# A change to a kernel

A Trainium2 kernel in raw Bass. Each change is traced through the code before it is run; then its result is given, and at the end why.

## The inputs

From the reference program:

~~~python
D_MODEL = 1024
BATCH = 1
SEQ = 512
DEPTH = 1
DEC_BATCH = 8
DEC_SEQ = 4
PAST_LEN = 4096
PAGE_SIZE = 128
H_RET = 4
DK_RET = D_MODEL // H_RET
DV_RET = 2 * DK_RET
D_RET_QK = H_RET * DK_RET
D_RET_V = H_RET * DV_RET
RET_CHUNK = 128
ROPE_BASE = 10000.0
GN_EPS = 1e-5
D_RNN = 1536
RNN_BLOCK = 128
N_RNN_BLOCKS = D_RNN // RNN_BLOCK
CONV_W = 4
LRU_C = 8.0
D_FF = -(-8 * D_MODEL // (3 * 256)) * 256
RMS_EPS = 1e-6
IN_WIDTHS = (D_RET_QK, D_RET_QK, D_RET_V, D_RET_V, D_RNN, D_RNN)
N_IN = sum(IN_WIDTHS)
SPLITS = tuple(int(s) for s in np.cumsum(IN_WIDTHS)[:-1])
kernel_name = "retnet_rglru_parallel_gated_decoder_step"
~~~

The reference program's inputs, by name, type and shape:

~~~text
x_prompt: float32 [1, 512, 1024]
x_sample: float32 [8, 4, 1024]
state_ret: float32 [1, 8, 4, 256, 512]
state_rnn_h: float32 [1, 8, 1536]
state_rnn_conv: float32 [1, 8, 3, 1536]
c_prompt: float32 [1, 1024]
c_sample: float32 [8, 1024]
w_ada: float32 [1, 1024, 6144]
b_ada: float32 [1, 6144]
norm_pre_mix: float32 [1, 1024]
norm_post_mix: float32 [1, 1024]
norm_pre_ffn: float32 [1, 1024]
norm_post_ffn: float32 [1, 1024]
w_in: float32 [1, 1024, 9216]
ret_gn_w: float32 [1, 2048]
w_br_ret: float32 [1, 2048, 1024]
conv_w: float32 [1, 4, 1536]
conv_b: float32 [1, 1536]
w_rg_a: float32 [1, 12, 128, 128]
b_rg_a: float32 [1, 1536]
w_rg_x: float32 [1, 12, 128, 128]
b_rg_x: float32 [1, 1536]
lru_param: float32 [1, 1536]
w_br_rnn: float32 [1, 1536, 1024]
w_mgate: float32 [1, 1024, 2048]
b_mgate: float32 [1, 2048]
w_out: float32 [1, 1024, 1024]
w_ffn_in: float32 [1, 1024, 5632]
w_ffn_out: float32 [1, 2816, 1024]
~~~

## The kernel

This version passes the check below. Parts that the changes do not touch are left out, as marked.

~~~python
from contextlib import ExitStack
import math
import numpy as np
import concourse.bass as bass
from concourse import mybir
ALU = mybir.AluOpType
ACT = mybir.ActivationFunctionType
F32 = mybir.dt.float32
F32R = mybir.dt.float32r
P = 128
D = 1024
KD = D // P
SEQ = 512
NB = 8
TS = 4
NS = NB * TS
T = SEQ + NS
HALF = T // 2
NSEQ = 1 + NB
PAST = 4096
H = 4
DK = 256
DV = 512
DR = 1536
# ... lines 25 to 28 left out
ET = DV // P
# ... lines 30 to 32 left out
VEC = {}
# ... lines 34 to 37 left out
    VEC[_name] = (_at, _n)
    _at += _n
NVEC = _at
CON = {}
# ... lines 42 to 47 left out
RAW = 2
STATES = 3
ADA_RING = 3
# ... lines 51 to 62 stand in the diff
    def __init__(self):
        self.slabs = []
        self.slab = {}
        self.tile = {}
        self.place = []
        self.kinds = {}
# ... lines 69 to 72 left out
        self.tile_end = {}
        self.bank = {}
        self.uses = [0] * 8
        self.pair = {}
        self.pair_uses = [0] * 4
# ... lines 78 to 85 stand in the diff
        if kind != "early":
            self.ringed.append(len(self.slabs))
        self.slabs.append((key, cols))
    def step(self, slab_key, tile_key=None):
        self.steps += 1
        if slab_key is not None:
            self.slab_end[self.slab[slab_key]] = self.steps
        if tile_key is not None:
            self.tile_end[tile_key] = self.steps
# ... lines 95 to 99 left out
        for side, key in enumerate(keys):
# ... lines 101 to 107 left out
        self.bank[key] = (b, self.uses[b])
        self.uses[b] += 1
    def use_pair(self, key, p):
        self.pair[key] = (p, self.pair_uses[p])
        self.pair_uses[p] += 1
# ... lines 113 to 116 left out
    after = {("v", 0): [], ("v", 1): ["tv0"], ("v", 2): ["tv1"], ("v", 3): ["tv2"], ("k", 0): ["tv3", "tvs"],
             ("q", 0): ["tk"]}
# ... lines 119 to 131 left out
        tiles += [("br", m) for m in range(KD)]
    return tiles + [("g", e) for e in range(ET)]
# ... lines 134 to 141 stand in the diff
    return (n - 2, n - 1) if n and n % 2 == 0 else ()
def recurrences_at(n):
# ... lines 144 to 148 left out
def make_plan():
    pl = Plan()
    ring = [0]
# ... lines 152 to 164 stand in the diff
        pl.add_tile(("br", h, m))
        pl.step(("br", h, m // 2, "w"), ("br", h, m))
# ... lines 167 to 172 left out
    def unit(h, name):
# ... lines 174 to 191 left out
        elif name[0] == "b":
            for d in range(2):
                bank(("sn", h, int(name[1]), d))
        elif name == "os":
# ... lines 196 to 204 stand in the diff
            pl.use_pair(("r", n - 1), 2)
            pl.use_pair(("i", n - 1), 3)
        pl.whole(("gr", n), 1, [KD])
# ... lines 208 to 210 left out
    pl.use_pair(("i", NR - 1), 3)
    for m in range(KD):
        pl.add_tile(("bn", m))
# ... lines 214 to 221 stand in the diff
            if name == "br":
                br_tile(h - 1, i)
# ... lines 224 to 249 left out
    for key in (("post", 0), ("pre2", 0), ("post", 1), ("pre2", 1)):
# ... lines 251 to 261 left out
    last = ("fo", KD - 1)
# ... lines 263 to 266 left out
    for i in range(len(FO_PARTS)):
        pl.step((*last, "w", i), (*last, 1))
    for half in range(2):
        bank(("post2", half))
# ... lines 271 to 278 stand in the diff
        return w["w_gb"][key[1]]
    if kind == "bn":
        return w["w_brnn"][key[1], key[3]]
    if kind in "qkvg":
# ... lines 283 to 289 left out
    if kind in ("fg", "fu"):
# ... lines 291 to 293 left out
def hybrid_layer_kernel(nc, w, out):
    pl = make_plan()
    def val(table, key):
        at, n = table[key]
        return slice(at, at + n)
    with ExitStack() as top:
        def sem(name):
            return top.enter_context(nc.semaphore(name))
        def sb(ctx, name, shape, dt=F32):
            return ctx.enter_context(nc.sbuf_tensor(name, shape, dt))
        ps = top.enter_context(nc.psum_tensor("ps", [P, 8, 512], F32))
        h_hi = sb(top, "h_hi", [P, KD, T], F32R)
        h_lo = sb(top, "h_lo", [P, KD, T], F32R)
        raw = sb(top, "raw", [P, RAW, COLS])
        w_hi = sb(top, "w_hi", [P, RING, COLS], F32R)
        w_lo = sb(top, "w_lo", [P, RING, COLS], F32R)
# ... lines 310 to 316 stand in the diff
        eps_rms = sb(top, "eps_rms", [P, 1])
# ... lines 318 to 337 stand in the diff
        y_hi = sb(rnn, "y_hi", [P, NR, T], F32R)
        y_lo = sb(rnn, "y_lo", [P, NR, T], F32R)
        xp = sb(rnn, "xp", [P, 2, 3 + SEQ])
# ... lines 341 to 401 left out
        a_lo = sb(ffn, "a_lo", [P, NF, T], F32R)
# ... lines 403 to 409 stand in the diff
        cosin_in, dec_in, xres_in = sem("cosin_in"), sem("dec_in"), sem("xres_in")
# ... lines 411 to 415 left out
        hi_ready, lo_ready = sem("hi_ready"), sem("lo_ready")
        multiplied = sem("multiplied")
# ... lines 418 to 420 left out
        pair_full = {b: sem(f"pair_full{b}") for b in (2, 3)}
# ... lines 422 to 428 stand in the diff
        rs_ready, x_scaled = sem("rs_ready"), sem("x_scaled")
# ... lines 430 to 433 left out
        sig_c, lru_e = sem("sig_c"), sem("lru_e")
# ... lines 435 to 445 left out
        def vcol(name, i, n=1):
            a = VEC[name][0] + i
            return vec[:, a:a + n]
        def ccol(name, i=0, n=None, rows=P):
            a, k = CON[name]
            n = k if n is None else n
            return con[0:rows, a + i:a + i + n]
# ... lines 453 to 466 left out
        def parts_of(i):
            kind, n = pl.place[i]
            if kind == "early":
                return early_hi[:, n, :], early_lo[:, n, :], None
            r = pl.ringed.index(i)
            return w_hi[:, r % RING, :], w_lo[:, r % RING, :], pl.ringed[r - RING] if r >= RING else None
        def samples(ap):
            return ap[:, SEQ:T].rearrange("p (b t) -> p b t", t=TS)
        def wait_tile(eng, key):
            eng.wait_ge(multiplied, pl.tile_end[key])
        def took(key):
            return taken[pl.tile[key] % 2], pl.tile[key] // 2 + 1
        def wait_took(eng, key):
            eng.wait_ge(*took(key))
        def wait_full(eng, key):
            b, u = pl.bank[key]
            eng.wait_ge(bank_full[b], u + 1)
# ... lines 484 to 486 left out
        def wait_freed(eng, key):
            eng.wait_ge(*freed(key))
        def wait_pair(eng, key):
            p, u = pl.pair[key]
            eng.wait_ge(pair_full[p], u + 1)
        def pair_freed(key):
            p, u = pl.pair[key]
            return pair_free[p], u + 1
        def states_stored(eng):
            for i in range(STATES):
                eng.wait_ge(s_stored[i], 16 * len(range(i, H * NB, STATES)))
            for i in range(2):
                eng.wait_ge(f_stored[i], 16 * H)
# ... lines 500 to 503 left out
        def raw_slab(i):
# ... lines 505 to 520 stand in the diff
        def rnn_memory_free(eng):
# ... lines 522 to 528 stand in the diff
            def done(self, ins, signal=None, value=None, wait=True):
                signal = self.step if signal is None else signal
# ... lines 531 to 533 left out
                if wait:
                    self.eng.wait_ge(signal, value)
# ... lines 536 to 542 stand in the diff
                    key, cols = pl.slabs[i]
                    place, loaded, _, last = raw_slab(i)
                    if last is not None:
                        sp.wait_ge(lo_ready, last + 1)
                    sp.dma_start(place[:, 0:cols], slab_source(w, key)).then_inc(loaded, 16)
                    nxt[0] += 1
            def load_x(i):
                sp.dma_start(x_in[:, 2 * i:2 * i + 2, :], w["x"][:, 2 * i:2 * i + 2, :]).then_inc(x_loaded[i], 16)
            sp.dma_start(con[:], w["con"]).then_inc(con_in, 16)
            load_x(0)
# ... lines 553 to 567 stand in the diff
            load_to(pl.slab[("v", 0, 1, "w", 0)])
            rnn_memory_free(sp)
            sp.dma_start(cosin[:], w["cosin"]).then_inc(cosin_in, 16)
            for h in range(H):
                load_to(pl.slab[("k", h, 0, "w", 0)])
                if h:
                    wait_freed(sp, ("sc", h - 1, JT - 1))
                sp.dma_start(dec[:], w["dec"][h]).then_inc(dec_in, 16)
            load_to(pl.slab[("wo", KD - 2 * EARLY, "w", 0)])
            sp.wait_ge(mix_ready, KD)
            states_stored(sp)
            sp.dma_start(xr_[:], w["x"]).then_inc(xres_in, 16)
            load_to(len(pl.slabs) - 1)
            for half in range(2):
                for k in range(KD):
                    sp.wait_ge(y_done, KD * half + k + 1)
                    sp.dma_start(out["y"][:, k, cols_of(half)], xr_[:, k, cols_of(half)]).then_inc(stored, 16)
            sp.wait_ge(stored, 16 * (1 + 2 * KD))
        @block.tensor
        def _(pe):
# ... lines 588 to 605 left out
            def project(key, parts, hi, lo, ready=None, base=0, after=None, before_last=None, before_tile=None):
                claim(key)
                k, total = 0, sum(parts)
                for i, n in enumerate(parts):
                    s = pl.slab[(*key, "w", i)]
                    pe.wait_ge(lo_ready, s + 1)
# ... lines 612 to 619 left out
                    mm.then_inc(multiplied, 1)
# ... lines 621 to 624 left out
            def take_bank(key):
# ... lines 626 to 628 left out
                return ps[:, b, :], bank_full[b]
            def take_pair(key):
                p, u = pl.pair[key]
# ... lines 632 to 666 stand in the diff
                    take_bank(("pre2", half))
                dst, full = ps[:, pl.bank[("pre2", half)][0], :], bank_full[pl.bank[("pre2", half)][0]]
                for k in ks:
                    pe.wait_ge(xsq_ready, KD * half + k + 1)
                    mm = nc.tensor.matmul(dst[:, 0:HALF], ccol("ones"), x1_sq[:, k, :], start=k == 0, stop=k == KD - 1)
                if k == KD - 1:
                    mm.then_inc(full, 1)
            def total_half(name, half, value):
                pe.wait_ge(norm_summed, value)
                dst, full = take_bank((name, half))
                nc.tensor.matmul(dst[:, 0:HALF], ccol("ones"), rsn[:, cols_of(half)], start=True,
                                 stop=True).then_inc(full, 1)
            pe.wait_ge(con_in, 16)
            for k in range(KD):
                pe.wait_ge(sq_ready, k + 1)
                for half in range(2):
                    mm = nc.tensor.matmul(ps[:, 6 + half, 0:HALF], ccol("ones"),
                                          sq_in[:, k, half * HALF:(half + 1) * HALF],
# ... lines 685 to 698 stand in the diff
                pe.wait_ge(xc_ready, n + 1)
                for g, name in enumerate(("r", "i")):
                    dst, full = take_pair((name, n))
                    for half in range(2):
# ... lines 703 to 715 stand in the diff
                if n == NR - 1:
                    recurrent_gates(n)
                for m in GATE_TILES.get(n, ()):
# ... lines 719 to 731 stand in the diff
                s = pl.slab[("br", h, m // 2, "w")]
                pe.wait_ge(lo_ready, s + 1)
# ... lines 734 to 738 left out
                mm.then_inc(multiplied, 1)
            def total(keys, src, ready, value):
                pe.wait_ge(ready, value)
                for half, key in enumerate(keys):
                    dst, full = take_bank(key)
                    nc.tensor.matmul(dst[:, 0:HALF], ccol("ones"), src[:, half * HALF:(half + 1) * HALF],
                                     start=True, stop=True).then_inc(full, 1)
# ... lines 746 to 749 left out
            def turn_v(h, e):
                wait_took(pe, ("v", h, e))
                dst, full = take_bank(("tv", h, e))
                for j in range(JT):
                    mm = nc.tensor.transpose(dst[:, j * P:(j + 1) * P], vf[:, e % 2, j * P:(j + 1) * P], ccol("ident"))
                mm.then_inc(full, 1)
            def turn_samples(key, src, n):
                dst, full = take_bank(key)
                for d in range(n):
                    mm = nc.tensor.transpose(dst[0:3 * NS, d * P:(d + 1) * P], src[:, d, :], ccol("ident"))
                mm.then_inc(full, 1)
            def turn_k(h):
                pe.wait_ge(k_ready, h + 1)
                for half in range(2):
                    dst, full = take_bank(("tk", h, half))
# ... lines 765 to 769 left out
                    mm.then_inc(full, 1)
                pe.wait_ge(k3_ready, h + 1)
                turn_samples(("tks", h), k3, 2)
            def score(h):
                pe.wait_ge(q_ready, h + 1)
                for j in range(JT):
                    dst, full = take_bank(("sc", h, j))
# ... lines 777 to 780 left out
                dst, full = take_bank(("scs", h))
# ... lines 782 to 785 left out
            def outputs(h, tiles):
# ... lines 787 to 790 left out
                for o in tiles:
                    dst, full = take_bank(("o", h, o))
                    for j in range(JT):
                        mm = nc.tensor.matmul(dst[:, j * P:SEQ], v_tok[:, j, o * P:(o + 1) * P],
                                              scores(j), start=j == 0, stop=j == JT - 1,
                                              skip_group_check=True)
                    mm.then_inc(full, 1)
            def final_state(h):
                for half in range(2):
                    wait_freed(pe, ("tk", h, half))
                for d in range(2):
                    dst, full = take_bank(("fs", h, d))
# ... lines 803 to 806 left out
            def sample(h, b):
# ... lines 808 to 814 left out
                at = 2 * NS * b
                for d in range(2):
# ... lines 817 to 819 left out
                    mm = nc.tensor.matmul(ps[0:NS, 7, :], q_st[:, d, at:at + NS], s_lo[:, e], start=False, stop=False,
                                          skip_group_check=True)
# ... lines 822 to 825 left out
                for d in range(2):
                    dst, full = take_bank(("sn", h, b, d))
# ... lines 828 to 830 left out
            def within_samples(h):
                wait_freed(pe, ("scs", h))
                wait_freed(pe, ("tvs", h))
                nc.tensor.matmul(ps[0:NS, 7, :], pms[:, :], v_raw[0:NS, :], start=False, stop=True,
                                 skip_group_check=True).then_inc(bank_full[7], 1)
            def turn_outputs(h):
                wait_freed(pe, ("os7", h))
                dst, full = take_bank(("os", h))
# ... lines 839 to 922 left out
            last = ("fo", KD - 1)
# ... lines 924 to 939 left out
        def _(act):
            own = Own(act, act_step)
            do = own.done
            nxt = [0]
            A = nc.scalar.activation
            def split_to(s):
                while nxt[0] <= s and nxt[0] < len(pl.slabs):
                    i = nxt[0]
                    cols = pl.slabs[i][1]
                    src, loaded, value, _ = raw_slab(i)
                    act.wait_ge(loaded, value)
                    hi, _, last = parts_of(i)
                    if last is not None:
                        act.wait_ge(multiplied, pl.slab_end[last])
                    A(hi[:, 0:cols], src[:, 0:cols], ACT.Copy).then_inc(hi_ready, 1)
                    nxt[0] += 1
            def ahead(key, part=0):
                split_to(pl.slab[(*key, "w", part)] + AHEAD)
            def evacuate(key, dst, func=ACT.Copy, **kw):
                wait_tile(act, key)
                do(A(halves(dst), out_tile(key), func, **kw), *took(key), wait=False)
            def hi_of_first(part):
                act.wait_ge(samples_ready, part + 1)
                for k in range(part * KD // 2, (part + 1) * KD // 2):
                    if k % 2:
                        x = x_in[:, k, 0:SEQ]
                        do(A(x, x, ACT.Identity, scale=scale1[:, k, 0:1], bias=mod[:, k, 0:1]))
                    else:
                        act.wait_ge(modulated, k // 2 + 1)
                    do(A(h_hi[:, k, :], x_in[:, k, :], ACT.Copy), h_hi_ready, wait=False)
# ... lines 970 to 974 left out
            def square_input(i):
                act.wait_ge(x_loaded[i], 16)
                for k in (2 * i, 2 * i + 1):
# ... lines 978 to 984 stand in the diff
                square_input(i)
            split_to(RING - 1)
            act.wait_ge(sq_used, 1)
# ... lines 988 to 1002 stand in the diff
                    act.wait_ge(ix_ready, n - 1)
# ... lines 1004 to 1012 left out
                do(A(u, rr[:, n % 2, :], ACT.Tanh, scale=c4[:, n:n + 1]), u_ready)
            def roots(tiles):
                for n in tiles:
# ... lines 1016 to 1028 stand in the diff
                if n >= 2:
                    act.wait_ge(xc_ready, n - 1)
# ... lines 1031 to 1033 left out
                wait_tile(act, ("xr", n))
                t = out_tile(("xr", n))
                do(A(halves(xc[:, n % 2, :]), t, ACT.Identity, scale=vcol("conv_w", 4 * n + 3), bias=vcol("conv_b", n)),
                   wait=False)
                do(A(xp[:, n % 2, 3:3 + HALF], t[:, 0, :], ACT.Copy), wait=False)
                do(A(xp[:, n % 2, 3 + HALF:3 + SEQ], t[:, 1, 0:SEQ - HALF], ACT.Copy), wait=False)
                do(A(xs[:, n % 2, :, 3:3 + TS], t[:, 1, SEQ - HALF:HALF].rearrange("p (b t) -> p b t", t=TS),
                     ACT.Copy), *took(("xr", n)), wait=False)
# ... lines 1042 to 1047 left out
                wait_tile(act, ("gr", n))
                do(A(halves(gelu[:, n % 3, :]), out_tile(("gr", n)), ACT.Gelu_apprx_tanh), *took(("gr", n)), wait=False)
# ... lines 1050 to 1052 left out
                for m in GATE_TILES.get(n, ()):
                    ahead(("gb", m))
# ... lines 1055 to 1061 stand in the diff
                wait_full(act, ("scs", h))
                act.wait_ge(qc_ready, h + 1)
                for k in range(ET):
                    do(A(square_of(k), oo[:, k, :], ACT.Square), o_squared, wait=False)
            def turned(key, dst, src, **kw):
                wait_full(act, key)
                do(A(dst, src, ACT.Copy, **kw), *freed(key), wait=False)
# ... lines 1069 to 1087 left out
            def unit(h, name):
# ... lines 1089 to 1095 left out
                elif name == "tk":
# ... lines 1097 to 1099 left out
                    for half in range(2):
                        wait_full(act, ("tk", h, half))
                        do(A(k_tok[:, 2 * half, :], spare(("tk", h, half))[:, 0:DK], ACT.Copy,
                             scale=ccol("kdec", 2 * half * H + h, 1)), wait=False)
# ... lines 1104 to 1241 left out
        def _(dve):
# ... lines 1243 to 1245 left out
            nxt = [0]
            def split_to(s):
                while nxt[0] <= s and nxt[0] < len(pl.slabs):
                    i = nxt[0]
                    cols = pl.slabs[i][1]
                    dve.wait_ge(hi_ready, i + 1)
                    hi, lo, _ = parts_of(i)
                    V.tensor_tensor(lo[:, 0:cols], raw_slab(i)[0][:, 0:cols], hi[:, 0:cols].bitcast(F32),
                                    ALU.subtract).then_inc(lo_ready, 1)
                    nxt[0] += 1
# ... lines 1256 to 1262 left out
            def for_samples(vals):
                return vals[:, :, 1:NSEQ].unsqueeze(3).to_broadcast([P, KD, NB, TS])
# ... lines 1265 to 1305 stand in the diff
                for vals, op in ((scale1, ALU.mult), (shift1, ALU.add)):
                    v = vals[:, ks, 1:NSEQ].unsqueeze(3).to_broadcast([P, KD // 2, NB, TS])
                    do(V.tensor_tensor(x, x, v, op), *((samples_ready, part + 1) if vals is shift1 else (None, None)))
                for k in range(ks.start, ks.stop + 1):
                    if k < ks.stop and k % 2 == 0:
                        x = x_in[:, k, 0:SEQ]
                        do(V.tensor_scalar(x, x, scale1[:, k, 0:1], shift1[:, k, 0:1], ALU.mult, ALU.add), modulated,
                           wait=False)
# ... lines 1314 to 1320 stand in the diff
                dve.wait_ge(hist_ready, n + 1)
                c, cs = xc[:, n % 2, 0:SEQ], samples(xc[:, n % 2, :])
# ... lines 1323 to 1337 left out
            def recur(n):
# ... lines 1339 to 1347 left out
                    dve.wait_ge(last_saved, n)
                do(V.tensor_tensor_scan(hs[:], u, bb[:], 0.0, ALU.mult, ALU.add), scanned)
# ... lines 1350 to 1358 stand in the diff
                ahead(("gr", n))
                for i in recurrences_at(n):
# ... lines 1361 to 1368 left out
            for m in range(KD):
                split_to(pl.slab[("bn", m, "w", 1)] + AHEAD)
                wait_took(dve, ("gb", m))
                wait_tile(dve, ("bn", m))
# ... lines 1373 to 1382 stand in the diff
            def rope(name, h, i):
                dst, signal = (q_r, q_ready) if name == "q" else (k_r, k_ready)
# ... lines 1385 to 1390 left out
                else:
                    do(V.tensor_tensor(halves(rot[:, 0, :]), x, sin, ALU.mult), wait=False)
                    do(V.tensor_tensor(halves(rot[:, 1, :]), x, cos, ALU.mult), *took((name, h, 1)))
                    do(V.tensor_tensor(dst[:, 0, :], dst[:, 0, :], rot[:, 0, :], ALU.subtract), wait=False)
# ... lines 1395 to 1416 left out
            def add_tiles(h):
                wait_full(dve, ("os", h))
                parts = ps[:, pl.bank[("os", h)][0], 0:ET * 2 * NS].rearrange("p (e c) -> p e c", e=ET)
# ... lines 1420 to 1571 left out
            def second_input(half):
                at = prompt_of(half)
# ... lines 1574 to 1634 left out
            first = len(items)
# ... lines 1636 to 1653 left out
        def _(pool):
# ... lines 1655 to 1676 left out
            def last(n):
# ... lines 1678 to 1709 left out
            for h in range(H):
# ... lines 1711 to 1722 left out
                for b in range(NB):
                    u = h * NB + b
                    if STATES <= u + 1 < H * NB:
                        last = u + 1 - STATES
# ... lines 1727 to 1741 left out
def constants():
    con = np.zeros((P, NCON), np.float32)
    def put(name, rows, a):
        at, n = CON[name]
# ... lines 1746 to 1750 left out
    ks = DK ** -0.5
# ... lines 1752 to 1766 left out
    kk, mm = w.shape
    return w.reshape(kk // P, P, mm // P, P).transpose(2, 1, 0, 3).reshape(mm // P, P, kk)
def kernel(**inputs):
# ... lines 1770 to 1772 left out
    at = {}
# ... lines 1774 to 1778 left out
    parts = {
# ... lines 1780 to 1794 left out
    q, k, v, g, xr, gr = (weight_tiles(win[:, a:b]) for a, b in zip(cuts[:-1], cuts[1:]))
# ... lines 1796 to 1800 left out
    at["w_brnn"] = weight_tiles(x["w_br_rnn"][0]).reshape(KD, P, 2, 6 * P).transpose(0, 2, 1, 3)
    at["w_bret"] = x["w_br_ret"][0].reshape(H, ET, P, 4, 2, P).transpose(0, 3, 2, 1, 4, 5).reshape(H, 4, P, ET * 2 * P)
# ... lines 1803 to 1810 stand in the diff
    nc = bacc.Bacc("TRN2", target_bir_lowering=False, num_devices=1, dynamic_dma_scratch_size=8192)
    arrays, ins, dst = {}, {}, {}
# ... lines 1813 to 1816 left out
    for name, shape in outs.items():
        dst[name] = nc.dram_tensor(f"out_{name}", shape, F32, kind="ExternalOutput").ap()
# ... lines 1819 to 1821 left out
    rnn = r["out_rnn"]
    last = rnn[:, :, 0:9].transpose(2, 1, 0).reshape(NSEQ, DR)
# ... lines 1824 to 1827 left out
~~~

## The check

Each version is built for the chip and then run in the instruction-level simulator with its race detector on. The run must end, and the outputs must be finite and agree with the reference within bounds. A version can fail by a data race, a semaphore race, a deadlock, NaN or inf, wrong values, a read of memory that it has not written, or a refusal by the build. The simulator fills memory that was never written with NaN and refuses most reads of bytes that still belong to an earlier tile.

## Change 1, to the kernel above

~~~diff
--- before.py
+++ after.py
@@ -51,12 +51,11 @@
 RING = 3
 AHEAD = 2
 COLS = 1024
-ADA_CHUNK = 512
-ADA_CHUNKS = 6 * D // ADA_CHUNK
-ADA_PARTS = 4
-ADA_START = 4
-FIRST = (0, 2, 1, 3)
-FIRST_SPLIT = (0, 2)
+ADA_BLOCKS = 6
+FIRST_BLOCKS = 2
+GROUPS = 4
+ADA_COLS = COLS // GROUPS
+ROWS = 32
 def gamma(h):
     return float(np.float32(1.0) - np.float32(2.0) ** np.float32(-5.0 - h))
 class Plan:
@@ -78,8 +77,6 @@
     def add_slab(self, key, cols):
         self.slab[key] = len(self.slabs)
         kind = "early" if key[0] in ("fg", "fu") and key[1] < EARLY else "raw"
-        if key[0] == "ad":
-            kind = "first" if key[1] < ADA_START else "ada"
         mine = self.kinds.setdefault(kind, [])
         self.place.append((kind, len(mine)))
         mine.append(len(self.slabs))
@@ -134,8 +131,8 @@
 GATE_TILES = {1: (0,), 4: (1,), 7: (2,), 10: (3,), NR - 1: (4, 5, 6, 7)}
 BN_PARTS = (NR // 2, NR // 2)
 def later_slabs(m, part):
-    first = ADA_PARTS * (ADA_START + m) + 2 * part
-    return first, first + 1
+    first = 4 * m + 2 * part
+    return [(FIRST_BLOCKS + j // KD, j % KD) for j in (first, first + 1)]
 def roots_at(n):
     if n == NR - 1 or n == NR:
         return (n - 1,)
@@ -152,13 +149,9 @@
     def bank(key):
         pl.use_bank(key, 4 + ring[0] % 3)
         ring[0] += 1
-    def chunk_slab(j):
-        c, i = divmod(j, ADA_PARTS)
-        pl.add_slab(("ad", c, "w", i), 2 * ADA_CHUNK)
-        pl.step(("ad", c, "w", i), ("ad", c))
-        if i == 0 and c >= ADA_START:
-            pl.use_pair(("ad", c), 2)
-            pl.use_pair(("adt", c), 3)
+    def block(b):
+        pl.use_pair(("ad", b), 2)
+        pl.use_pair(("adt", b), 3)
     def br_tile(h, m):
         if m % 2 == 0:
             pl.add_slab(("br", h, m // 2, "w"), ET * 2 * P)
@@ -196,9 +189,6 @@
             bank(("os", h))
         elif name == "mean":
             mean(h - 1)
-    for c in FIRST:
-        for i in FIRST_SPLIT:
-            chunk_slab(ADA_PARTS * c + i)
     for n in range(NR):
         pl.whole(("xr", n), 1, [KD])
         if n:
@@ -214,8 +204,9 @@
         for i, n in enumerate(BN_PARTS):
             pl.add_slab(("bn", m, "w", i), n * P)
             pl.step(("bn", m, "w", i), ("bn", m))
-            for j in later_slabs(m, i):
-                chunk_slab(j)
+            for b, k in later_slabs(m, i):
+                if k == 0:
+                    block(b)
     for h in range(H):
         after = retention_units(h)
         for name, i in head_tiles(h):
@@ -271,8 +262,6 @@
     return pl
 def slab_source(w, key):
     kind = key[0]
-    if kind == "ad":
-        return w["w_ada"][key[1], key[3]]
     if kind in ("xr", "gr"):
         return w["w_rnn"][key[1], 0 if kind == "xr" else 1]
     if kind == "gb":
@@ -310,7 +299,6 @@
         vec = sb(top, "vec", [P, NVEC])
         con = sb(top, "con", [P, NCON])
         mod = sb(top, "mod", [P, 48, NSEQ])
-        scale1 = sb(top, "scale1", [P, KD, NSEQ])
         scale2 = sb(top, "scale2", [P, KD, NSEQ])
         gate1 = sb(top, "gate1", [P, KD, NSEQ])
         gate2 = sb(top, "gate2", [P, KD, NSEQ])
@@ -318,20 +306,21 @@
         eps_gn = sb(top, "eps_gn", [P, 1])
         c4 = sb(top, "c4", [P, NR])
         c2n = sb(top, "c2n", [P, NR])
-        csil = sb(top, "csil", [P, KD, NSEQ])
-        c_st = sb(top, "c_st", [P, KD, 2 * NSEQ], F32R)
+        c_rows = sb(top, "c_rows", [P, KD, ROWS])
+        csil = c_rows[:, :, 0:NSEQ]
         start = ExitStack()
         x_in = sb(start, "x_in", [P, KD, T])
+        scale1 = sb(start, "scale1", [P, KD, NSEQ])
         sq_in = sb(start, "sq_in", [P, KD, T])
         rs_in = sb(start, "rs_in", [P, T])
         tiny = sb(start, "tiny", [P, 6, 16])
-        ada_raw = sb(start, "ada_raw", [P, ADA_START * ADA_PARTS, COLS])
-        ada_row0 = sb(start, "ada_row0", [2 * NSEQ, 2, ADA_CHUNK])
+        ada_raw = sb(start, "ada_raw", [P, FIRST_BLOCKS * KD, COLS])
+        ada_row0 = sb(start, "ada_row0", [P, FIRST_BLOCKS, ADA_COLS])
         start.close()
         gbr_scope = ExitStack()
         gbr = sb(gbr_scope, "gbr", [P, KD, T])
         rnn = ExitStack()
-        ada_row = sb(rnn, "ada_row", [2 * NSEQ, 2, ADA_CHUNK])
+        ada_row = sb(rnn, "ada_row", [P, ADA_COLS])
         ada_late = sb(rnn, "ada_late", [P, ADA_RING, COLS])
         rnn_out = sb(rnn, "rnn_out", [P, NR, 36])
         rg_w = sb(rnn, "rg_w", [P, NR, 2, P])
@@ -403,7 +392,7 @@
         ffn.close()
         vec_in, con_in, rg_in = sem("vec_in"), sem("con_in"), sem("rg_in")
         x_loaded = [sem(f"x_loaded{i}") for i in range(4)]
-        ada_in = [sem(f"ada_in{i}") for i in range(ADA_START * ADA_PARTS)]
+        ada_in = [sem(f"ada_in{i}") for i in range(FIRST_BLOCKS * KD)]
         late_in = [sem(f"late_in{i}") for i in range(ADA_RING)]
         raw_in = [sem(f"raw_in{i}") for i in range(RAW)]
         early_in = [sem(f"early_in{i}") for i in range(2 * EARLY)]
@@ -422,7 +411,7 @@
         pair_free = {b: sem(f"pair_free{b}") for b in (2, 3)}
         dve_step, act_step, pool_step = sem("dve_step"), sem("act_step"), sem("pool_step")
         row_ready, turned0, cond_ready = sem("row_ready"), sem("turned0"), sem("cond_ready")
-        chunk_done = sem("chunk_done")
+        block_done, late_used, rows_clear = sem("block_done"), sem("late_used"), sem("rows_clear")
         sq_ready, sq_used, sq_added, std_ready = (sem(n) for n in ("sq_ready", "sq_used", "sq_added", "std_ready"))
         o_summed, o_squared, sq_summed, norm_summed = (sem(n) for n in ("o_summed", "o_squared", "sq_summed",
                                                                         "norm_summed"))
@@ -505,16 +494,7 @@
             kind, n = pl.place[i]
             if kind == "early":
                 return early_raw0[:, n, :] if n < 4 else early_raw1[:, n - 4, :], early_in[n], 16, None
-            if kind == "raw":
-                return (raw[:, n % RAW, :], raw_in[n % RAW], 16 * (n // RAW + 1),
-                        pl.kinds[kind][n - RAW] if n >= RAW else None)
-            if kind == "first":
-                n = first_place(pl.slabs[i][0][1], pl.slabs[i][0][3])
-                return ada_raw[:, n, :], ada_in[n], 16, None
-            return (ada_late[:, n % ADA_RING, :], late_in[n % ADA_RING], 16 * (n // ADA_RING + 1),
-                    pl.kinds[kind][n - ADA_RING] if n >= ADA_RING else None)
-        def first_place(c, i):
-            return ADA_PARTS * FIRST.index(c) + i
+            return raw[:, n % RAW, :], raw_in[n % RAW], 16 * (n // RAW + 1), pl.kinds[kind][n - RAW] if n >= RAW else None
         def scores(j):
             at = sum(SEQ - i * P for i in range(j))
             return pm[:, at:at + SEQ - j * P]
@@ -522,7 +502,7 @@
             for m in (KD - 2, KD - 1):
                 wait_took(eng, ("bn", m))
             eng.wait_ge(stored, 16)
-            wait_pair(eng, ("adt", ADA_CHUNKS - 1))
+            wait_pair(eng, ("adt", ADA_BLOCKS - 1))
         class Own:
             def __init__(self, eng, step):
                 self.eng, self.step, self.count = eng, step, {}
@@ -536,7 +516,16 @@
         block = top.enter_context(nc.Block())
         @block.sync
         def _(sp):
-            nxt = [len(pl.kinds["first"])]
+            nxt = [0]
+            late = [0]
+            def load_late(n):
+                while late[0] < n:
+                    j = late[0]
+                    if j >= ADA_RING:
+                        sp.wait_ge(late_used, j - ADA_RING + 1)
+                    sp.dma_start(ada_late[:, j % ADA_RING, :], w["w_ada"][FIRST_BLOCKS + j // KD, j % KD])\
+                        .then_inc(late_in[j % ADA_RING], 16)
+                    late[0] += 1
             def load_to(s):
                 while nxt[0] <= s and nxt[0] < len(pl.slabs):
                     i = nxt[0]
@@ -553,15 +542,17 @@
             sp.dma_start(vec[:], w["vec"]).then_inc(vec_in, 16)
             for i in range(1, 4):
                 load_x(i)
-            for c in FIRST:
-                for i in range(ADA_PARTS):
-                    n = first_place(c, i)
-                    sp.dma_start(ada_raw[:, n, :], w["w_ada"][c, i]).then_inc(ada_in[n], 16)
+            for n in range(FIRST_BLOCKS * KD):
+                sp.dma_start(ada_raw[:, n, :], w["w_ada"][n // KD, n % KD]).then_inc(ada_in[n], 16)
             load_to(pl.slab[("gr", 0, "w", 0)])
             sp.wait_ge(h_ready, KD)
             sp.wait_ge(c4_ready, 1)
             sp.dma_start(rg_w[:], w["w_rg"]).then_inc(rg_in, 16)
-            load_to(pl.slab[("bn", KD - 1, "w", 1)])
+            load_to(pl.slab[("bn", 0, "w", 0)])
+            for m in range(KD):
+                for part in range(2):
+                    load_to(pl.slab[("bn", m, "w", part)])
+                    load_late(4 * m + 2 * part + 2)
             sp.wait_ge(last_saved, NR)
             sp.wait_ge(tails_saved, NR)
             sp.dma_start(out["rnn"], rnn_out[:]).then_inc(stored, 16)
@@ -632,35 +623,15 @@
                 if u:
                     pe.wait_ge(pair_free[p], u)
                 return ps[:, 2 * p:2 * p + 2, :], pair_full[p]
-            def modulation(q):
-                c, i = divmod(q, ADA_PARTS)
-                dst = ps[:, c if c < ADA_START else 4, :]
-                if c < ADA_START and i not in FIRST_SPLIT:
-                    n = first_place(c, i)
-                    pe.wait_ge(ada_in[n], 16)
-                    for j in range(2):
-                        mm = nc.tensor.matmul(dst[0:NSEQ, :], csil[:, 2 * i + j, :],
-                                              ada_raw[:, n, j * ADA_CHUNK:(j + 1) * ADA_CHUNK], start=False,
-                                              stop=i == ADA_PARTS - 1 and j == 1, skip_group_check=True)
-                    if i == ADA_PARTS - 1:
-                        mm.then_inc(chunk_done, 1)
-                    return
-                if c >= ADA_START and i == 0:
-                    take_pair(("ad", c))
-                s = pl.slab[("ad", c, "w", i)]
-                pe.wait_ge(lo_ready, s + 1)
-                for j in range(2):
-                    for p, part in enumerate(parts_of(s)[0:2]):
-                        mm = nc.tensor.matmul(dst[0:2 * NSEQ, :], c_st[:, 2 * i + j, :],
-                                              part[:, j * ADA_CHUNK:(j + 1) * ADA_CHUNK],
-                                              start=i == 0 and j == 0 and p == 0,
-                                              stop=i == ADA_PARTS - 1 and j == 1 and p == 1,
-                                              skip_group_check=True)
-                mm.then_inc(multiplied, 1)
+            def modulation(bank, k, slab, last):
+                for g in range(GROUPS):
+                    mm = nc.tensor.matmul(ps[g * ROWS:(g + 1) * ROWS, bank, 0:ADA_COLS], c_rows[:, k, :],
+                                          slab[:, g * ADA_COLS:(g + 1) * ADA_COLS], start=k == 0, stop=k == KD - 1,
+                                          skip_group_check=True)
+                mm.then_inc(last, 1)
             def ada_turn(rows, dst, signal):
-                for j in range(ADA_CHUNK // P):
-                    mm = nc.tensor.transpose(dst[:, 2 * j * NSEQ:2 * (j + 1) * NSEQ], rows[:, j * P:(j + 1) * P],
-                                             ccol("ident", 0, 2 * NSEQ, 2 * NSEQ))
+                for j in range(ADA_COLS // P):
+                    mm = nc.tensor.transpose(dst[:, j * P:(j + 1) * P], rows[:, j * P:(j + 1) * P], ccol("ident"))
                 mm.then_inc(signal, 1)
             def add_squares(half, ks):
                 if ks[0] == 0:
@@ -685,14 +656,15 @@
                                           start=k == 0, stop=k == KD - 1)
             mm.then_inc(sq_used, 1)
             pe.wait_ge(cond_ready, 1)
-            def turn_first(n):
-                pe.wait_ge(row_ready, n + 1)
-                ada_turn(ada_row0[:, n % 2, :], ps[:, 4 + n // 2, 8 * NSEQ * (n % 2):], turned0)
-            for n, c in enumerate(FIRST):
-                for i in range(ADA_PARTS):
-                    modulation(ADA_PARTS * c + i)
-                if n:
-                    turn_first(n - 1)
+            def turn_first(b):
+                pe.wait_ge(row_ready, b + 1)
+                ada_turn(ada_row0[:, b, :], ps[:, 4 + b, :], turned0)
+            for b in range(FIRST_BLOCKS):
+                for k in range(KD):
+                    pe.wait_ge(ada_in[b * KD + k], 16)
+                    modulation(2 + b, k, ada_raw[:, b * KD + k, :], block_done)
+                    if b and k == 2:
+                        turn_first(0)
             def recurrent_gates(n):
                 if n == 0:
                     pe.wait_ge(rg_in, 16)
@@ -703,13 +675,13 @@
                         mm = nc.tensor.matmul(dst[:, half, 0:HALF], rg_w[:, n, g, :],
                                               xc[:, n % 2, half * HALF:(half + 1) * HALF], start=True, stop=True)
                     mm.then_inc(full, 1)
-            def turn_later(c):
-                pe.wait_ge(*pair_freed(("ad", c)))
-                dst, full = take_pair(("adt", c))
-                ada_turn(ada_row[:, c % 2, :], dst[:, 0, :], full)
+            def turn_later(b):
+                pe.wait_ge(*pair_freed(("ad", b)))
+                dst, full = take_pair(("adt", b))
+                ada_turn(ada_row, dst[:, 0, :], full)
             for n in range(NR):
                 project(("xr", n), [KD], h_hi, h_lo, h_ready if n == 0 else None, 0,
-                        before_tile=None if n else {KD // 2: lambda: turn_first(ADA_START - 1)})
+                        before_tile=None if n else {KD // 2: lambda: turn_first(1)})
                 if n:
                     recurrent_gates(n - 1)
                 project(("gr", n), [KD], h_hi, h_lo)
@@ -719,13 +691,17 @@
                     project(("gb", m), [KD], h_hi, h_lo)
             for m in range(KD):
                 def modulate(part, m=m):
-                    for q in later_slabs(m, part):
-                        modulation(q)
-                c = ADA_START + m - 1
+                    for j, (b, k) in enumerate(later_slabs(m, part)):
+                        n = 4 * m + 2 * part + j
+                        if k == 0:
+                            take_pair(("ad", b))
+                        pe.wait_ge(late_in[n % ADA_RING], 16 * (n // ADA_RING + 1))
+                        modulation(4, k, ada_late[:, n % ADA_RING, :], late_used)
+                b = FIRST_BLOCKS + m // 2 - 1
                 project(("bn", m), BN_PARTS, y_hi, y_lo, y_ready if m == 0 else None, 0,
                         after=[lambda: modulate(0), lambda: modulate(1)],
-                        before_last=(lambda c=c: turn_later(c)) if m else None)
-            turn_later(ADA_CHUNKS - 1)
+                        before_last=(lambda b=b: turn_later(b)) if m and m % 2 == 0 else None)
+            turn_later(ADA_BLOCKS - 1)
             def branch(h, m):
                 if m == 0:
                     pe.wait_ge(r_ready, ET * (h + 1))
@@ -978,7 +954,8 @@
                     do(A(sq_in[:, k, :], x_in[:, k, :], ACT.Square), sq_ready, wait=False)
             square_input(0)
             act.wait_ge(vec_in, 16)
-            do(A(csil[:], vec[:, val(VEC, "c")].rearrange("p (k c) -> p k c", k=KD), ACT.Sigmoid), sig_c, wait=False)
+            act.wait_ge(rows_clear, 1)
+            do(A(csil, vec[:, val(VEC, "c")].rearrange("p (k c) -> p k c", k=KD), ACT.Sigmoid), sig_c, wait=False)
             do(A(tiny[:, 0, 0:NR], vec[:, val(VEC, "lru")], ACT.Abs))
             do(A(tiny[:, 1, 0:NR], tiny[:, 0, 0:NR], ACT.Exp, scale=-1.0), lru_e, wait=False)
             for i in range(1, 4):
@@ -988,15 +965,10 @@
             act.wait_ge(eps_ready, 1)
             do(A(halves(rs_in[:]), ps[:, 6:8, 0:HALF], ACT.Sqrt, bias=eps_rms[:, 0:1], scale=1.0 / D), std_ready,
                wait=False)
-            for n, c in enumerate(FIRST):
-                split_to(pl.slab[("ad", c, "w", FIRST_SPLIT[-1])] + AHEAD)
-                act.wait_ge(chunk_done, n + 1)
-                if n >= 2:
-                    act.wait_ge(turned0, n - 1)
-                do(A(ada_row0[:, n % 2, :], ps[0:2 * NSEQ, c, :], ACT.Copy), row_ready, wait=False)
-                if n == 2:
-                    hi_of_first(0)
-            hi_of_first(1)
+            for b in range(FIRST_BLOCKS):
+                act.wait_ge(block_done, KD * (b + 1))
+                do(A(ada_row0[:, b, :], ps[:, 2 + b, 0:ADA_COLS], ACT.Copy), row_ready, wait=False)
+                hi_of_first(b)
             def gates(n):
                 if n >= 2:
                     act.wait_ge(scanned, n - 1)
@@ -1016,13 +988,11 @@
                     do(A(ee[:, n % 2, :], rr[:, n % 2, :], ACT.Exp, scale=c2n[:, n:n + 1]), e_ready, wait=False)
                 for n in tiles:
                     do(A(su[:, n % 2, :], uu[:, n % 2, :], ACT.Sqrt), su_ready, wait=False)
-            def modulation_rows(m):
-                c = ADA_START + m
-                split_to(pl.slab[("ad", c, "w", ADA_PARTS - 1)] + AHEAD)
-                act.wait_ge(multiplied, pl.tile_end[("ad", c)])
-                if m >= 2:
-                    wait_pair(act, ("adt", c - 2))
-                do(A(ada_row[:, c % 2, :], ps[0:2 * NSEQ, 4, :], ACT.Copy), *pair_freed(("ad", c)), wait=False)
+            def modulation_rows(b):
+                act.wait_ge(late_used, KD * (b - FIRST_BLOCKS + 1))
+                if b > FIRST_BLOCKS:
+                    wait_pair(act, ("adt", b - 1))
+                do(A(ada_row[:, :], ps[:, 4, 0:ADA_COLS], ACT.Copy), *pair_freed(("ad", b)), wait=False)
             act.wait_ge(h_ready, KD)
             for n in range(NR):
                 ahead(("xr", n))
@@ -1055,7 +1025,8 @@
                     evacuate(("gb", m), gbr[:, m, :], ACT.Sigmoid, bias=vcol("b_gb", m))
             for m in range(KD):
                 split_to(pl.slab[("bn", m, "w", 1)] + AHEAD)
-                modulation_rows(m)
+                if m % 2:
+                    modulation_rows(FIRST_BLOCKS + m // 2)
             def gn_squares(h):
                 for half in range(2):
                     wait_freed(act, ("mu", h, half))
@@ -1265,41 +1236,37 @@
             def lo_of_input(first, x, k):
                 dve.wait_ge(h_hi_ready, first + k + 1)
                 do(V.tensor_tensor(h_lo[:, k, :], x, h_hi[:, k, :].bitcast(F32), ALU.subtract), h_ready)
+            do(V.memset(c_rows[:], 0.0), rows_clear)
             do(V.memset(eps_rms[:], RMS_EPS))
             do(V.memset(eps_gn[:], GN_EPS), eps_ready)
             dve.wait_ge(sig_c, 1)
-            do(V.tensor_tensor(csil[:], csil[:], vec[:, val(VEC, "c")].rearrange("p (k c) -> p k c", k=KD), ALU.mult))
-            do(V.tensor_copy(c_st[:, :, 0:NSEQ], csil[:]))
-            do(V.tensor_tensor(c_st[:, :, NSEQ:2 * NSEQ], csil[:], c_st[:, :, 0:NSEQ].bitcast(F32), ALU.subtract),
+            do(V.tensor_tensor(csil, csil, vec[:, val(VEC, "c")].rearrange("p (k c) -> p k c", k=KD), ALU.mult),
                cond_ready)
             dve.wait_ge(lru_e, 1)
             e, z = (tiny[:, i, 0:NR] for i in (1, 2))
             do(V.tensor_scalar(z, e, 2.0, None, ALU.add))
             do(V.reciprocal(z, z))
             do(V.tensor_tensor(z, z, e, ALU.mult), z_ready)
-            split_to(pl.slab[("ad", FIRST[1], "w", FIRST_SPLIT[-1])])
+            split_to(RING - 1)
             dve.wait_ge(std_ready, 1)
             do(V.reciprocal(rs_in[:], rs_in[:]))
             for k in range(KD):
-                if k == KD // 2:
-                    split_to(pl.slab[("ad", FIRST[2], "w", FIRST_SPLIT[-1])])
                 do(V.tensor_tensor(x_in[:, k, :], x_in[:, k, :], rs_in[:], ALU.mult), wait=False)
-            split_to(pl.slab[("ad", FIRST[3], "w", FIRST_SPLIT[-1])])
-            def add_bias(c, n, src):
-                t = ADA_CHUNK // P
-                bias = vcol("b_ada", t * c, t * n).unsqueeze(2).to_broadcast([P, t * n, NSEQ])
-                dst = mod[:, t * c:t * (c + n), :]
-                parts = src[:, 0:2 * t * n * NSEQ].rearrange("p (t c) -> p t c", c=2 * NSEQ)
-                do(V.tensor_tensor(dst, parts[:, :, 0:NSEQ], bias, ALU.add))
-                return V.tensor_tensor(dst, dst, parts[:, :, NSEQ:2 * NSEQ], ALU.add)
+            def add_bias(tile, src, g, n):
+                per = ADA_COLS // P
+                bias = vcol("b_ada", tile, per * n).rearrange("p (g j) -> p g j", j=per)
+                parts = src[:, 0:ADA_COLS].rearrange("p (j g c) -> p g j c", j=per, c=ROWS)
+                dst = mod[:, tile:tile + per * n, :].rearrange("p (g j) c -> p g j c", j=per)
+                return V.tensor_tensor(dst, parts[:, g:g + n, :, 0:NSEQ],
+                                       bias.unsqueeze(3).to_broadcast([P, n, per, NSEQ]), ALU.add)
             def channels(name):
                 return vcol(name, 0, KD).unsqueeze(2).to_broadcast([P, KD, NSEQ])
             shift1 = mod[:, 0:KD, :]
             def first_input(part):
                 ks = slice(part * KD // 2, (part + 1) * KD // 2)
-                dve.wait_ge(turned0, 2 * part + 2)
+                dve.wait_ge(turned0, part + 1)
                 for n in (0, 1):
-                    do(add_bias(FIRST[2 * part + n], 1, ps[:, 4 + part, 8 * NSEQ * n:]))
+                    do(add_bias(KD * n + ks.start, ps[:, 4 + part, :], 2 * n, 2))
                 do(V.scalar_tensor_tensor(scale1[:, ks, :], mod[:, KD + ks.start:KD + ks.stop, :], 1.0,
                                           channels("n_pre")[:, ks, :], ALU.add, ALU.mult))
                 x = x_in[:, ks, SEQ:T].rearrange("p k (b t) -> p k b t", t=TS)
@@ -1314,7 +1281,6 @@
                     if k > ks.start:
                         lo_of_input(0, x_in[:, k - 1, :], k - 1)
             first_input(0)
-            split_to(pl.slab[("xr", 0, "w", 0)])
             first_input(1)
             def conv(n):
                 wait_took(dve, ("xr", n))
@@ -1350,9 +1316,9 @@
                 wait_took(dve, ("gr", n))
                 do(V.tensor_tensor(bb[:], hs[:], gelu[:, n % 3, :], ALU.mult))
                 split_x(y_hi[:, n, :], y_lo[:, n, :], bb[:], y_ready)
-            def ada_out(c):
-                wait_pair(dve, ("adt", c))
-                do(add_bias(c, 1, ps[:, 6, :]), *pair_freed(("adt", c)))
+            def ada_out(b):
+                wait_pair(dve, ("adt", b))
+                do(add_bias(KD * b, ps[:, 6, :], 0, GROUPS), *pair_freed(("adt", b)))
             for n in range(NR):
                 ahead(("xr", n))
                 conv(n)
@@ -1373,10 +1339,9 @@
                 t, c = took(("bn", m))
                 do(V.tensor_tensor(halves(gbr[:, m, :]), halves(gbr[:, m, :]), out_tile(("bn", m)), ALU.mult), t, c,
                    wait=False)
-                if m:
-                    ada_out(ADA_START + m - 1)
-                split_to(pl.slab[("ad", ADA_START + m, "w", ADA_PARTS - 1)] + AHEAD)
-            ada_out(ADA_CHUNKS - 1)
+                if m and m % 2 == 0:
+                    ada_out(FIRST_BLOCKS + m // 2 - 1)
+            ada_out(ADA_BLOCKS - 1)
             do(V.tensor_tensor(gate1[:], mod[:, 2 * KD:3 * KD, :], channels("n_post"), ALU.mult))
             do(V.scalar_tensor_tensor(scale2[:], mod[:, 4 * KD:5 * KD, :], 1.0, channels("n_pre2"), ALU.add, ALU.mult))
             do(V.tensor_tensor(gate2[:], mod[:, 5 * KD:6 * KD, :], channels("n_post2"), ALU.mult))
@@ -1803,8 +1768,9 @@
     at["w_out"] = weight_tiles(x["w_out"][0])
     at["w_fin"] = np.stack([weight_tiles(x["w_ffn_in"][0][:, :FF]), weight_tiles(x["w_ffn_in"][0][:, FF:])], axis=1)
     at["w_fo"] = weight_tiles(x["w_ffn_out"][0])
-    at["w_ada"] = x["w_ada"][0].reshape(ADA_PARTS, 2, P, ADA_CHUNKS, ADA_CHUNK).transpose(3, 0, 2, 1, 4).reshape(
-        ADA_CHUNKS, ADA_PARTS, P, 2 * ADA_CHUNK)
+    ada = x["w_ada"][0].reshape(KD, P, 2 * FIRST_BLOCKS + 2 * (ADA_BLOCKS - FIRST_BLOCKS), 2 * ADA_COLS)
+    order = [0, 2, 1, 3] + list(range(4, ada.shape[2]))
+    at["w_ada"] = ada[:, :, order, :].reshape(KD, P, ADA_BLOCKS, COLS).transpose(2, 0, 1, 3)
     at["w_rg"] = np.stack([x["w_rg_a"][0], x["w_rg_x"][0]], axis=1).transpose(2, 0, 1, 3)
     at["state"] = x["state_ret"][0]
     outs = {"y": (P, KD, T), "rnn": (P, NR, 36), "rp": (H, DK, DV), "rs": (NB, H, DK, DV)}
~~~

### Trace

1. Hunks in order.
   - Constants: `ADA_CHUNK`, `FIRST` and `FIRST_SPLIT` go. `ADA_BLOCKS` 6, `FIRST_BLOCKS` 2, `GROUPS` 4, `ADA_COLS` 256 and `ROWS` 32 come.
   - Plan: "ad" slabs leave the slab list, `block(b)` takes pairs 2 and 3, and `later_slabs` returns (block, k).
   - Buffers: `csil`/`c_st` become `c_rows`, `scale1` moves to `start`, `ada_row0` and `ada_row` shrink, and `ada_raw` stays at 16 slabs.
   - Semaphores: `block_done`, `late_used` and `rows_clear` are new.
   - `raw_slab`: only the early and raw kinds remain.
   - SP: `nxt = [0]`, `load_late`, and direct loads of 16 first slabs.
   - PE: `modulation` writes four 32-partition groups of banks 2, 3 and 4. Turns write banks 4, 5 and 6.
   - ACT: the `csil` wait, first-block copies and `modulation_rows`; the `ad` `split_to` calls go.
   - DVE: memset of `c_rows`, `split_to(RING - 1)`, `add_bias`, `ada_out`.
   - Host: `w_ada` is reordered.

2. Space. Top: `c_rows` is 8·32·4 = 1024 bytes. It replaces 288 + 576, and `scale1` (288) leaves. Start: +288 and −2048. Rnn: −3072. Every scope shrinks, so no space fault follows.

3. Are the stationary columns defined? `do(V.memset(c_rows[:], 0.0), rows_clear)` precedes `act.wait_ge(rows_clear, 1)`, then ACT's Sigmoid into columns 0..8, then the DVE multiply on `sig_c`, and PE waits `cond_ready`. Columns 9..31 are zeros. Closed.

4. Is the new matmul legal? The stationary operand is [128, 32] fp32, the moving one is [128, 256] fp32, and the output is partitions 32g..32g+31 of one bank, 1024 bytes. The Trainium skill (TensorE: Matmul & The Clock Gate) allows output starts 0/32/64/96 as column tiles. The PSUM page gives the zero region as bank × quadrants written, so four `start=k == 0` groups clear four separate quadrants. Different column tiles may share a bank. Closed.

5. Layout. Transposing [128 rows, 128 columns] gives column j·128 + 32g + c. `add_bias` views it as "(j g c)" with j = 2 and c = 32, and group g, part j is channel tile 2g + j. For block 0 the host order 0, 2, 1, 3 in 512-column units gives shift tiles 0..3 then scale tiles 8..11. `first_input(0)` writes `KD * 0 + 0` from groups 0..1 and `KD * 1 + 0` from groups 2..3. Block 1 gives tiles 4..7 and 12..15, and `first_input(1)` agrees. Block b ≥ 2 holds tiles 8b..8b+7. Values agree.

6. Late ring. The last trip, m = 7 and part = 1, gives indices 30 and 31, so 32 slabs fill four blocks. SP reuses a slot after `late_used >= j - 2`. For j = 9 that is 7, meaning slab 6 is used, in part 1 of m = 1. PE needs only `bn` slabs already loaded there. `modulation_rows(2)` runs at m = 1 with `late_used >= 8`. PE takes ("ad", 3) at m = 2 after that free, and `turn_later(2)` comes before the last of m = 2. `modulation_rows(3)` waits ("adt", 2) before rewriting `ada_row`. The last is `turn_later(5)` with `ada_out(5)`. Closed.

7. Scope overlap of the late ring and `scale1`. `load_late` follows `sp.wait_ge(h_ready, KD)`. The eighth `h_ready` follows all `x_in` modulation, and also `turned0` 2, hence `block_done` 16. Reads of `ada_raw` and the printed reads of `scale1` are finished. Closed for the printed lines.

8. What did the removed slabs carry for the waits around them? Formerly the first eight entries of `pl.slabs` were "ad" slabs in `ada_raw`. Now the plan starts with `for n in range(NR): pl.whole(("xr", n), 1, [KD])`, then `pl.whole(("gr", n), 1, [KD])`. `project` reads `pl.slab[(*key, "w", i)]` for each of `[KD]`, one part. With one slab per part, slab 0 is ("xr", 0), slab 1 is ("gr", 0), and slab 2 belongs to n = 1, since `GATE_TILES` has no entry for 0. The body of `whole` is left out, but the printed keys and part lists give this count. All three slabs are raw kind, n = 0, 1, 2.

9. Who loads slab 2? SP starts with `nxt = [0]`. It issues con, x, vec and the 16 first slabs, then `load_to(pl.slab[("gr", 0, "w", 0)])`. The loop `while nxt[0] <= s` sends slabs 0 and 1, so `raw_in[0]` and `raw_in[1]` reach 16. Next come `sp.wait_ge(h_ready, KD)` and `sp.wait_ge(c4_ready, 1)`. Slab 2 is sent only by the following `load_to(pl.slab[("bn", 0, "w", 0)])`, so it needs `h_ready` = 8 first.

10. Who needs slab 2 earlier? After the squares, ACT keeps the unchanged line `split_to(RING - 1)`, that is `split_to(2)`. For i = 2, `raw_slab` returns `raw[:, 0, :]`, `raw_in[0]` and value 16 · (2 // 2 + 1) = 32. `act.wait_ge(loaded, value)` therefore asks for `raw_in[0] >= 32`, while only 16 can arrive. Before the change the same call covered three "ad" slabs, each with its own `ada_in`. The largest early target was slab 7 + `AHEAD` = 9, which was ("gr", 0), and that one is loaded.

11. Can `h_ready` reach 8 without ACT? `h_ready` on this path comes from `lo_of_input`, which waits `h_hi_ready`. `h_hi_ready` comes from `hi_of_first`, called in the `for b in range(FIRST_BLOCKS)` loop, which stands after `split_to(RING - 1)` on the same ACT stream. A blocked ACT wait holds everything behind it. DVE also stops, at its new `split_to(RING - 1)`, on `hi_ready >= 3`, which only ACT's third split can give. The cycle is SP (`h_ready`) → DVE (`h_hi_ready`, `hi_ready`) → ACT (`raw_in[0] >= 32`) → SP.

12. Could another increment rescue it? Index n % RAW = 0 is fed only by raw slabs 0, 2, 4…, all through the one `load_to`. `RAW` stays 2. An escape would need ("gr", 0) at index 2 or higher, and no printed `add_slab` or `whole` puts anything before or between. The cycle stands.

13. Weighing. Operands, layout, space, pair order and the late ring trace clean. The startup cycle depends on no timing: ACT stalls before its Sqrt of the squares, so nothing reaches the outputs. The forecast is a deadlock at startup, met ahead of any value comparison. The small remaining doubt is the unseen body of `whole`.

Verdict before the run: it deadlocks (chance of passing: 4 in 100).

### Result

The version deadlocked.

~~~text
DeadlockException: Deadlock detected!
simulate(): machine quiescent with 56 timeline(s) still parked — deadlock:
  core 0 I-11452: parked on SemWait { wait: SyncWait { sync_type: semaphore, id: 126, ant_name: Some("raw_in0"), wait_mode: sem_ge_imm, wait_value: Some(32), wait_reg: None }, receive_overhead_ns: 8 }
  core 0 I-13089: parked on SemWait { wait: SyncWait { sync_type: semaphore, id: 149, ant_name: Some("hi_ready"), wait_mode: sem_ge_imm, wait_value: Some(3), wait_reg: None }, receive_overhead_ns: 7 }
  core 0 I-15458: parked on SemWait { wait: SyncWait { sync_type: semaphore, id: 192, ant_name: Some("h_ready"), wait_mode: sem_ge_imm, wait_value: Some(8), wait_reg: None }, receive_overhead_ns: 35 }
[cut]
~~~

## Trying a fix

Steps 9 to 12 of the trace found this. `raw_in0` waiting for 32 is ACT's split of slab 2, `hi_ready` waiting for 3 is DVE's, and `h_ready` waiting for 8 is likely Pool's wait. The message is cut. Both engines must stop early at slab `RAW - 1`, the last one loaded.

~~~diff
--- before.py
+++ after.py
@@ -961,5 +961,5 @@
             for i in range(1, 4):
                 square_input(i)
-            split_to(RING - 1)
+            split_to(RAW - 1)
             act.wait_ge(sq_used, 1)
             act.wait_ge(eps_ready, 1)
@@ -1248,5 +1248,5 @@
             do(V.reciprocal(z, z))
             do(V.tensor_tensor(z, z, e, ALU.mult), z_ready)
-            split_to(RING - 1)
+            split_to(RAW - 1)
             dve.wait_ge(std_ready, 1)
             do(V.reciprocal(rs_in[:], rs_in[:]))
~~~

Slabs 0 and 1 are loaded before SP waits on `h_ready`, so ACT reaches `hi_of_first` and DVE reaches `first_input`. Slab 2 is split by `ahead(("xr", 0))`, once ACT has waited for `h_ready` 8. No space or count changes. The late ring and the pair order trace without a cycle. The remaining risk is a hidden fault in code that had not yet run, such as a left-out read of `scale1` or a shape in `add_bias`. Chance of passing: 85 in 100.

The patched version passed the check.

The pass confirms that nothing before `h_ready` needs slab 2, and it tests the left-out lines that the forecast doubted; the patched version was not run on a chip. It cures the cycle and adds no order. It gives up only slab 2's early split. "Both engines must stop early" is too strong: SP could issue slab 2 before `sp.wait_ge(h_ready, KD)`, since its `lo_ready` 1 comes from DVE's split of slab 0. That was not run.

## Why change 1 failed

The rule comes from the code: a wait cannot be met when the increments it counts are issued only after another wait that depends on the waiting engine's own later instructions. Before the change, slabs 0 to 7 were "ad" slabs, and each of the three that this ACT line covered had its own `ada_in`, so it waited on none of the raw ring. On a chip the same waits would never be met, so it would hang (not run).

The trace in hindsight. Step 10 decided it, with steps 9 and 11, and all three hold.

Steps 8 and 13 left the body of `whole` open. The message bears out the count of one slab per part. The patched version keeps the operands, layout and late ring that steps 2 to 7 cleared, and its pass shows no second fault behind the first.

To carry over. When entries leave the front of a shared slab list, recompute each fixed prefetch such as `split_to(RING - 1)`: which slab it now reaches, which semaphore value it waits for, and whether the loader issues that slab before a wait that depends on the same engine.
